# A change to a kernel

A Trainium2 kernel in raw Bass. Each change is traced through the code before it is run; then its result is given, and at the end why.

## The inputs

From the reference program:

~~~python
D_MODEL = 2048
BATCH = 1
SEQ = 256
DEPTH = 1
D_MIX = D_MODEL
C_CONV = D_MIX // 2
HEAD_DIM = 64
N_HEADS = (D_MIX - C_CONV) // HEAD_DIM
N_KV = 2
GROUP = N_HEADS // N_KV
ATTN_W = N_HEADS * HEAD_DIM
KV_W = N_KV * HEAD_DIM
CONV_WIDTH = 31
WINDOW = 128
BLOCK = 128
LN_EPS = 1e-5
NEG_INF = -1e30
DEEPNORM_ALPHA = (2 * DEPTH) ** 0.25
DEEPNORM_BETA = (8 * DEPTH) ** -0.25
SPLIT_SIZES = (C_CONV, C_CONV, C_CONV, ATTN_W, KV_W, KV_W, ATTN_W)
D_IN = sum(SPLIT_SIZES)
SPLIT_POINTS = tuple(int(p) for p in np.cumsum(SPLIT_SIZES)[:-1])
MEM_LEN = 256
EPS = 1e-6
NEG = -1e30
BIG = 1e30
NSA_HEADS = 8
NSA_KV_HEADS = 2
NSA_GROUP = NSA_HEADS // NSA_KV_HEADS
NSA_DK = 128
NSA_DV = 128
CMP_LEN = 32
CMP_STRIDE = 16
CMP_HIDDEN = 256
SEL_BLOCK = 64
SEL_TOP = 16
WINDOW_2 = 512
NSA_QBLOCK = 64
GLA_HEADS = 4
GLA_DK = 128
GLA_DV = 256
GLA_GATE_RANK = 16
GLA_GATE_NORM = 16.0
GLA_CHUNK = 64
D_MIX_2 = NSA_HEADS * NSA_DV + GLA_HEADS * GLA_DV
MEM_HEADS = 4
MEM_DH = 128
def setup_inputs(seed=0):
    out = dict(first_inputs(seed))
    for name, value in second_inputs(seed + 1).items():
        if name != "x":
            out[name + "_2"] = value
    return out
def setup_inputs(seed=0):
    import zlib
    import numpy as np
    out = dict(_drawn_inputs(seed))
    spreads = {}
    factors = {'b_in': 7.48,
     'conv_b': 6.968,
     'conv_ln_g': 2.712,
     'conv_ln_b': 8.0,
     'sinks': 8.0,
     'g_q_2': 2.92,
     'g_kc_2': 7.798,
     'g_ks_2': 5.559,
     'g_kw_2': 5.297,
     'b_gk_2': 3.714,
     'g_gla_out_2': 3.132,
     'g_cross_2': 8.0,
     'g_mem_2': 8.0,
     'g_cq_2': 8.0,
     'g_ck_2': 8.0,
     'g_ffn_2': 8.0}
    for name, (base, spread) in spreads.items():
        noise = np.random.default_rng([zlib.crc32(name.encode()), seed]).standard_normal(out[name].shape)
        drawn = base * np.exp(spread * noise) if base else spread * noise
        out[name] = jnp.asarray(drawn.astype(out[name].dtype))
    for name, factor in factors.items():
        out[name] = (out[name] * factor).astype(out[name].dtype)
    return out
~~~

## The kernel

This version passes the check below. Parts that the changes do not touch are left out, as marked.

~~~python
from contextlib import ExitStack
import concourse.bass as bass
from concourse import mybir
P = 128
ALU = mybir.AluOpType
ACT = mybir.ActivationFunctionType
F32 = mybir.dt.float32
F32R = mybir.dt.float32r
I32 = mybir.dt.int32
U8 = mybir.dt.uint8
AX_X = mybir.AxisListType.X
T = 256
TT = T // P
D = 2048
KT = D // P
NG = 512
STEP = 2
CHUNK = 4
LEAD = 3
NSLOT = 4
NRAW = 4
C = 1024
TAPS = 31
HEADS = 16
HD = 64
KVH = 2
# ... lines 27 to 30 left out
QH = 8
DK = 128
# ... lines 33 to 36 left out
MH = 4
# ... lines 38 to 43 left out
def stack_kernel(nc, a, out):
    w_in, w_out, w_in2, w_out2 = a["w_in"][0], a["w_out"][0], a["w_in_2"][0], a["w_out_2"][0]
    groups = []
    def group(name, w, col, n, kt=KT, k0=0, x0=0, opens=True, closes=True):
        groups.append(dict(name=name, w=w, col=col, n=n, kt=kt, k0=k0, x0=x0, opens=opens, closes=closes))
# ... lines 49 to 62 left out
    group("mk", a["w_ck_2"][0], 0, NG)
    for name, col, n in (("ncmp", 1024, 512), ("nq0", 0, 512), ("nq1", 512, 512), ("nslc", 1536, 512),
                         ("nwin", 2048, 512), ("glq0", 2560, 280), ("lq1", 2840, 256),
                         ("lar0", 4632, 272), ("lk", 3096, 512), ("lv0", 3608, 512), ("lv1", 4120, 512),
                         ("lr1", 4904, 512), ("lr2", 5416, 256)):
        group(name, w_in2, col, n)
    output_groups("w2o", w_out2)
    group("mq", a["w_cq_2"][0], 0, NG)
    group("mv", a["w_cv_2"][0], 0, NG)
    for j in range(4):
        group(f"co{j}", a["w_co_2"][0], NG * j, NG, kt=4)
    PARTS = ((0, 6), (6, 5))
    for part, (g0, n) in enumerate(PARTS):
# ... lines 76 to 83 stand in the diff
        g["i"], g["s0"], g["ns"] = i, at_step, g["kt"] // STEP
        at_step += g["ns"]
        if g["opens"]:
            g["pair"], g["turn"] = opened % 2, opened // 2
            opened += 1
        else:
            first_half = G[g["name"] + "first"]
            g["pair"], g["turn"] = first_half["pair"], first_half["turn"]
    compress_after = [("nq0", 5), ("nq1", 0), ("nq1", 3), ("nq1", 6),
                      ("nslc", 1), ("nslc", 4), ("nslc", 7), ("nwin", 2)]
# ... lines 94 to 117 left out
    with ExitStack() as ctx:
        def sem(name):
            return ctx.enter_context(nc.semaphore(name))
# ... lines 121 to 125 left out
        def put(name, kib, shape, dt=F32):
            return place(name, at0 + kib, shape, dt)
# ... lines 128 to 142 left out
        ident = const("ident", [P, P])
# ... lines 144 to 147 left out
        convw = const("convw", [P, 8, 32])
# ... lines 149 to 163 left out
        ps_m = [ctx.enter_context(nc.psum_tensor(f"ps_m{i}", [P, NG], F32)) for i in range(4)]
        s_raw = [sem(f"raw_landed{i}") for i in range(NRAW)]
        s_first = [sem(f"first_k_tiles_landed{k}") for k in range(STEP)]
# ... lines 167 to 197 left out
        def raw_view(s):
            c, n = chunk_of_step[s], step_cols[s]
            half = (s - chunks[c]["step"]) * STEP * n
# ... lines 201 to 203 left out
        def evacuated(e, g, later=None):
            e.wait_ge(s_free[pair_of(g)], TT * (g["turn"] + 1) + plus(later, TT))
        def psum_ready(e, g, later=None):
            e.wait_ge(s_used, g["s0"] + g["ns"] + plus_steps(later))
# ... lines 208 to 220 left out
        def build_pe(pe, name, src, before=None, only=None, later=None):
# ... lines 222 to 271 left out
        def A(buf, k0=0):
# ... lines 273 to 279 left out
        def gemm(pe, g, j, opH, opL, before=None, later=None, used=1, each=None):
# ... lines 281 to 288 left out
            for k in range(STEP):
# ... lines 290 to 292 left out
                first, final = g["opens"] and kk == 0, g["closes"] and kk == g["kt"] - 1
# ... lines 294 to 321 left out
        def gemm_T(pe, g, j, before=None):
# ... lines 323 to 328 left out
            for k in range(STEP):
# ... lines 330 to 336 left out
                first, final = kk == 0, kk == g["kt"] - 1
# ... lines 338 to 345 left out
        def split_hi(act, s, later=None):
# ... lines 347 to 354 left out
            if s >= NSLOT:
                act.wait_ge(s_used, s - NSLOT + 1 + plus_steps(later))
            act.copy(step_view(hi, s), raw_view(s)).then_inc(s_hi, 1)
        def split_lo(dve, s, later=None):
# ... lines 359 to 368 left out
            if s >= NSLOT:
                dve.wait_ge(s_used, s - NSLOT + 1 + plus_steps(later))
# ... lines 371 to 381 left out
        hT = put("hT", 136, [P, 8, T + TAPS - 1])
        cT = put("cT", 145.25, [P, 8, T])
# ... lines 384 to 414 left out
        s_cols = sem("param_columns_in_psum")
        s_colsb = sem("param_columns_ready")
        s_stga = sem("staged_through_act")
        s_pad = sem("conv_input_padded")
        s_conv = sem("conv_taps")
        s_tap0 = sem("conv_first_tap")
# ... lines 421 to 431 left out
        s_lns = sem("conv_ln_sums")
# ... lines 433 to 440 left out
        s_lng = sem("conv_gated")
        s_ych = sem("y_conv_hi")
        s_ycl = sem("y_conv_lo")
# ... lines 444 to 502 left out
        colq = stat[:, 37:38]
        mean_ln = stat[:, 38:40]
# ... lines 505 to 511 stand in the diff
        keysL = [put("keysL0", 160, [P, 8, T], F32R), put("keysL1", 112, [P, 8, T], F32R)]
        keys = put("keys", 132, [P, TT, MH * DK])
        sq_m = put("sq_m", 128, [P, D])
# ... lines 515 to 535 left out
        s_gul = sem("hidden_operand_lo")
# ... lines 537 to 569 left out
        s_csc = sem("cmp_scores")
# ... lines 571 to 594 left out
        s_mem = sem("mem_squares_landed")
# ... lines 596 to 599 left out
        s_back = sem("memory_operand_and_keys_back")
        kept_hi = nc.dram_tensor("kept_hi", (P, KT, T), F32R, kind="Internal").ap()
        kept_lo = nc.dram_tensor("kept_lo", (P, KT, T), F32R, kind="Internal").ap()
# ... lines 603 to 609 stand in the diff
        @block.sync
        def _(sp):
            def load(c, src=None, later=None):
                ch = chunks[c]
                if c >= NRAW:
                    old = chunks[c - NRAW]
                    if old["step"] is None:
                        sp.wait_ge(s_direct, old["direct"] + 1)
                    else:
                        sp.wait_ge(s_lo, old["step"] + 2 + plus_steps(later))
                dst = raw[:, c % NRAW, :ch["k"] * ch["n"]].rearrange("p (k n) -> p k n", k=ch["k"])
                if "halves" in ch:
                    for ks, landed in (((0, 1), s_first[0]), ((1, STEP), s_first[1]), ((STEP, CHUNK), s_raw[0])
                                       ) if c == 0 else (((0, CHUNK), s_raw[c % NRAW]),):
                        for h in range(2):
                            sp.dma_start(dst[:, slice(*ks), h * T:(h + 1) * T], ch["halves"][h][:, slice(*ks), :]
                                         ).then_inc(landed, 16)
                else:
                    sp.dma_start(dst, ch["src"] if src is None else src).then_inc(s_raw[c % NRAW], 16)
# ... lines 629 to 634 stand in the diff
                    sp.dma_start(w_gk2[:], a["w_gk2_2"][0]).then_inc(s_p2, 16)
                    for i, w in enumerate(("w_ck2_2", "w_cv2_2")):
                        sp.dma_start(w_c2[:, i], a[w][0].rearrange("(k p) n -> p k n", p=P)).then_inc(s_p2, 16)
                if c < 4:
                    sp.dma_start(x[:, :, c * NG:(c + 1) * NG],
                                 a["x"][0].rearrange("(t p) d -> p t d", p=P)[:, :, c * NG:(c + 1) * NG]
                                 ).then_inc(s_x[c], 16)
                if g is not None and g["name"] in bias_groups and c == g["c0"]:
                    i = bias_groups.index(g["name"])
                    if 2 <= i < 5:
                        evacuated(sp, G[bias_groups[i - 2]])
                    if i >= 5:
                        sp.wait_ge(bias_used, i - 4)
# ... lines 648 to 651 left out
                if g is not None and g["name"] in ("wo3", "mk") and c == g["c0"]:
                    i = ("wo3", "mk").index(g["name"])
                    sp.wait_ge(s_pv, HEADS)
                    sp.wait_ge(s_sqs, TT)
                    sp.dma_start(ln_rows[:, i, :], a[("ln_g", "ln_b")[i]][0].partition_broadcast(P)).then_inc(s_lnr, 16)
            def load_groups(names, it):
                two = [G[name] for name in names]
                steps = sum(g["ns"] for g in two)
                for g in two:
                    w = g["w"].rearrange("(k p) n -> p k n", p=P)
                    for c in range(g["kt"] // CHUNK):
                        k = g["k0"] + CHUNK * c
                        further = NG if names[0].startswith("fg") else 2 * NG
                        load(g["c0"] + c, w[:, k:k + CHUNK, bass.ds(g["col"] + it * further, NG)], (it, steps))
            for part, (g0, n) in enumerate(PARTS):
                with sp.Fori(0, n) as it:
                    load_groups((f"fg{g0}", f"fu{g0}"), it)
                if n * 2 % NRAW == 0:
# ... lines 670 to 676 stand in the diff
                evacuated(sp, G[f"fd1{j}"])
                sp.dma_start(rows[:, :, j * NG:(j + 1) * NG], x[:, :, j * NG:(j + 1) * NG]).then_inc(s_out, 16)
            for t in range(TT):
                for h in range(2):
                    c = slice(3 * NG + h * T, 3 * NG + (h + 1) * T)
                    sp.wait_ge(s_tail, TT * t + h + 1)
                    sp.dma_start(rows[:, t, c], x[:, t, c]).then_inc(s_out, 16)
            sp.wait_ge(s_out, 7 * 16)
# ... lines 685 to 689 left out
        def _(pool):
# ... lines 691 to 739 left out
            pool.memset(hT[:, :, 0:TAPS - 1], 0.0).then_inc(s_pad, 1)
            window_mask()
            for u in range(HEADS // 2):
# ... lines 743 to 748 left out
                                   ).then_inc(s_pw, 16)
                pool.wait_ge(s_pw, 16 * 4 * (u + 1))
                if u >= 2:
# ... lines 752 to 763 stand in the diff
                pool.dma_start(kept_lo[:, 8 * h:8 * h + 8, :], keysL[h][:]).then_inc(s_kept, 16)
            layer_two_constants()
            evacuated(pool, G["mk"])
# ... lines 767 to 769 left out
            pool.wait_ge(s_yn2, 2 * QH)
# ... lines 771 to 773 left out
            pool.wait_ge(s_xl, built("y2", KT))
# ... lines 775 to 790 left out
        after_kv = G["kv"]["s0"] + 8
        KT_AT = after_kv + 2
        pair_slot = {after_kv + 4 + 3 * u: u for u in range(HEADS // 2)}
        SM, EX, TB, PV, NM = 1, 2, 3, 10, 13
        GATE = [G["ag1"]["s0"] + 5, G["ga0"]["s0"] + 7]
        LN = G["ga1"]["s0"] + 6
        first_wo = G["wo0first"]["s0"]
# ... lines 798 to 810 stand in the diff
                pe.transpose(ps_m[2][:, 0:NCOL], param_rows[0:NCOL, :], ident[0:NCOL, 0:NCOL])
                pe.transpose(ps_m[2][:, NCOL:197], pe_rows[:, :], ident[0:96, 0:96]).then_inc(s_cols, 1)
                for c in range(8):
                    last = pe.transpose(ps_m[3][:, 32 * c:32 * c + TAPS], cw_rows[:, c * P:(c + 1) * P],
                                        ident[0:TAPS, 0:TAPS])
                last.then_inc(s_cols, 1)
            def k_T():
                evacuated(pe, G["kv"])
                pe.wait_ge(s_colsb, 2)
                for h in range(KVH):
                    for t in range(TT):
                        last = pe.transpose(ps_m[2][:, h * T + t * P:h * T + (t + 1) * P],
                                            k_dup[:, t, h].rearrange("p a b -> p (a b)"), ident[:])
# ... lines 824 to 856 left out
                    if p - PV - h in pair_slot:
                        pv(pair_slot[p - PV - h], h)
            def channel_parts(i, src):
# ... lines 860 to 866 stand in the diff
                for c in range(8):
                    q = 32 * (c % 4)
                    last = pe.matmul(ps_m[1][q:q + 32, 0:T], ones[:, 0:32], src[:, c, :], start=(c < 4), stop=(c >= 4),
                                     tile_position=(0, q))
                last.then_inc(s_lns, 1)
            def channel_mean(i):
                pe.wait_ge(s_lnw, 1)
                pe.wait_ge(s_lnp, i + 1)
                pe.matmul(ps_m[2 * i][:, 0:T], wsum[:], ln_part[:], start=True, stop=True).then_inc(s_lns, 1)
# ... lines 876 to 903 left out
            def before_wo(g):
                def wait(j):
                    if g["name"] == "wo0first":
                        pe.wait_ge(s_xl, built("yattn", 2 * j + 2))
                    if g["name"] == "wo0":
                        pe.wait_ge(s_ycl, j + 1)
# ... lines 910 to 946 left out
            def direct(n):
                i, c = divmod(n, 4)
                if n == 0:
                    pe.wait_ge(s_xl, built("h", KT))
# ... lines 951 to 974 left out
            def compressed_v():
                pe.wait_ge(s_t2c, t2[0])
                for kv in range(KVH):
                    for hk in range(2):
                        last = pe.matmul(ps_m[1][:, (1 + kv) * P:(2 + kv) * P],
# ... lines 980 to 993 stand in the diff
                    pe.wait_ge(s_c2v, 2)
                    pe.wait_ge(s_t2c, t2[0])
                else:
                    pe.wait_ge(s_cyn, i)
                pe.matmul(ps_m[1][:], pTc[:, t, kv, :], vc_bd[:, kv].rearrange("p r d -> p (r d)"), start=True,
                          stop=True).then_inc(s_cpv, 1)
            def scores2(u):
                br, h = divmod(u, QH)
# ... lines 1002 to 1017 left out
            def pv2(u):
                br, h = divmod(u, QH)
                v_, kv = (vs, vw)[br], h // 4 * DK
# ... lines 1021 to 1042 left out
            def level_products(i):
                bank = ps_m[2 + i % 2]
                if i == 0:
                    pe.wait_ge(s_t2c, t2[0])
                    pe.wait_ge(s_yn2, 2 * QH)
                    pe.wait_ge(s_pTc2, 2 * QH)
# ... lines 1049 to 1105 left out
            for g in groups[18:31]:
                for j in range(g["ns"]):
# ... lines 1108 to 1128 left out
                    if here == ("nslc", 5):
                        nq_T(6)
                    if here == ("nslc", 6):
# ... lines 1132 to 1139 stand in the diff
                    if here == ("nwin", 6):
                        compressed_v()
                    if here == ("glq0", 0):
                        rows_T([pc[:, t, 4 * kv:4 * kv + 4, :].rearrange("p h n -> p (h n)") for t in range(TT) for kv in range(KVH)], 6)
# ... lines 1144 to 1183 left out
            for g in groups[31:37]:
                for j in range(g["ns"]):
                    gemm(pe, g, j, y_operand(y2H, aH[:, 8:]), y_operand(y2L, aL[:, 8:]),
                         (lambda j: pe.wait_ge(s_xl, built("y2", g["x0"] + 2 * j + 2)))
# ... lines 1188 to 1222 left out
            for g in groups[37:39]:
                for j in range(g["ns"]):
# ... lines 1225 to 1242 left out
                    if here == ("mq", 7):
                        pe.wait_ge(s_xl, built("hq", KT))
# ... lines 1245 to 1277 left out
            def gate_up(i, hidden=None, later=None):
                for g in (G[f"fg{i}"], G[f"fu{i}"]):
                    for j in range(g["ns"]):
# ... lines 1281 to 1283 left out
                        if g["name"] == "fg0" and j < 4:
                            hf_T([j + 4])
            for part, (g0, n) in enumerate(PARTS):
# ... lines 1287 to 1297 stand in the diff
                    if t == 1:
                        last.then_inc(s_used, 1)
                if t == 0:
                    last.then_inc(s_last, 1)
        @block.scalar
        def _(act):
# ... lines 1304 to 1306 left out
            def silu_gate(j):
                evacuated(act, G[f"ag{j}"])
                act.activation(stg[:], stg[:], ACT.Silu).then_inc(s_stga, 1)
            def conv_gate(j):
                g = G[f"cm{j}"]
                psum_ready(act, g)
                act.wait_ge(s_colsb, 1)
                if j >= 2:
                    evacuated(act, G[f"cm{j - 2}"])
# ... lines 1316 to 1319 left out
            def first_tap(j):
                evacuated(act, G[f"cm{j}"])
                act.wait_ge(s_pad, 1)
                act.wait_ge(s_colsb, 2)
# ... lines 1324 to 1329 stand in the diff
                for ct in range(4):
                    last = act.activation(dst(ct), ps_g[pair_of(g)][ct // 2][:, (ct % 2) * T:(ct % 2 + 1) * T], func,
                                          bias=cols[:, b + ct:b + ct + 1])
                    if ct % 2:
# ... lines 1334 to 1348 left out
            def part_copy(i):
                act.wait_ge(s_lns, 2 * i + 1)
# ... lines 1351 to 1357 left out
            def conv_hi(q):
                act.wait_ge(s_lng, q + 1)
                act.copy(aH[:, 8 + 2 * q:10 + 2 * q, :], cT[:, 2 * q:2 * q + 2, :]).then_inc(s_ych, 1)
# ... lines 1361 to 1366 left out
            for g in groups[:17]:
                for j in range(g["ns"]):
# ... lines 1369 to 1374 left out
                    split_hi(act, p + LEAD)
                    for c in range(4):
                        if p == G[f"cm{c}"]["s0"] + 8:
# ... lines 1378 to 1383 stand in the diff
                        act.activation(mem_rows[:, t, :], mem_rows[:, t, :], ACT.Square, accum_out=ss_m[:, t:t + 1]
                                       ).then_inc(s_sqs, 1)
                        act.wait_ge(s_sqs, t + 1)
                    if here == ("q1", 0):
                        columns("q0", lambda ct: qT[:, ct, :], ACT.Identity, BQ)
                    if here == ("kv", 0):
                        columns("q1", lambda ct: qT[:, 4 + ct, :], ACT.Identity, BQ + 4)
# ... lines 1391 to 1450 left out
            def row_squares(part, c0, c1):
                act.wait_ge(s_xn, 4 + part)
                for t in range(TT):
                    if part or t:
                        act.wait_ge(s_act, 2 * part + t)
# ... lines 1456 to 1489 left out
            def level_exp(i):
                act.wait_ge(s_gE, i)
                act.activation(E[i % 2][:], E[i % 2][:], ACT.Exp, scale=1.0 / 16.0).then_inc(s_gX, 1)
# ... lines 1493 to 1498 left out
            def log_sigmoid(part):
# ... lines 1500 to 1502 left out
                elif part == 1:
                    act.wait_ge(s_z, 1)
                    act.activation(QK[1][:], QK[1][:], ACT.Exp, scale=-1.0).then_inc(s_z, 1)
# ... lines 1506 to 1508 left out
            def nsa_squares(n):
                t, h = divmod(n, QH)
                if n == 0:
                    act.wait_ge(s_yn2, 2 * QH)
# ... lines 1513 to 1666 left out
            def exps3(u):
                act.wait_ge(s_sm3, u + 1)
                for t in range(TT):
                    last = act.activation(sS3[:, u, t, :], head_bank(u)[:, t * T:(t + 1) * T], ACT.Exp,
                                          scale=ss_cq[:, t * MH + u:t * MH + u + 1], bias=mx3[:, u, t:t + 1],
# ... lines 1672 to 1719 left out
            def gate_up(i, hidden=None, at=None, later=None):
# ... lines 1721 to 1728 left out
                for j in range(8):
# ... lines 1730 to 1732 left out
                    if j == 0:
# ... lines 1734 to 1736 left out
                        if i >= 1:
                            evacuated(act, G[f"fu{i - 1}"], later)
                        for t in range(TT):
                            act.activation(sg[:, t, :], ps_g[pair_of(g)][t][:], ACT.Silu, scale=ss_x3[:, t:t + 1]
                                           ).then_inc(s_free[pair_of(g)], 1)
            for part, (g0, n) in enumerate(PARTS):
# ... lines 1743 to 1749 stand in the diff
                    split_hi(act, first + j)
                    if j == 6:
                        hidden_hi(g0 + n - 1, A(guH, 4 * (n - 1)))
                first += turn
                with act.Fori(0, steps // turn) as it:
                    for j in range(turn):
                        split_hi(act, first + j, (it, turn))
                for j in range(steps // turn * turn, steps):
                    split_hi(act, first + j)
        @block.vector
        def _(dve):
# ... lines 1761 to 1764 left out
            split_to = [0]
            def keep_up(p):
                for q in range(split_to[0], p + LEAD + 1):
                    split_lo(dve, q)
                    split_to[0] = q + 1
# ... lines 1770 to 1773 left out
            dve.wait_ge(s_cols, 1)
            dve.tensor_copy(cols[:], ps_m[2][:, 0:197]).then_inc(s_colsb, 1)
            dve.wait_ge(s_cols, 2)
            dve.tensor_copy(convw[:, :, 0:TAPS], ps_m[3][:, 0:256].rearrange("p (c k) -> p c k", c=8)[:, :, 0:TAPS]
                            ).then_inc(s_colsb, 1)
# ... lines 1779 to 1791 left out
            def evac_gate(j):
# ... lines 1793 to 1795 left out
                for t in range(TT):
                    dve.tensor_tensor(stg[:, t, :], ps_g[pair_of(g)][t][:], b, ALU.add).then_inc(s_free[pair_of(g)], 1)
            def conv_input(j):
                g = G[f"cm{j}"]
                psum_ready(dve, g)
                dve.wait_ge(s_stga, j + 1)
                for c in range(2):
                    ct = 2 * j + c
                    dve.scalar_tensor_tensor(out=hT[:, ct, TAPS - 1:], in0=ps_g[pair_of(g)][0][:, c * T:(c + 1) * T],
# ... lines 1805 to 1825 stand in the diff
                    dve.wait_ge(s_pool, WINDOW_CONSTS)
                    link(dve.tensor_scalar(nsk[:], sinks[:], -1.0, None, ALU.mult))
# ... lines 1828 to 1830 left out
                for h in range(2):
                    last = dve.scalar_tensor_tensor(out=sS[:, b + h, :], in0=ps_m[h][:, 0:3 * P], scalar=HD ** -0.5,
                                                    in1=mask1[:], op0=ALU.mult, op1=ALU.add)
                link(last)
                two = mx[:, 2 * u:2 * u + 2, :]
                dve.tensor_reduce(two[:, :, 0], sS[:, b:b + 2, 0:P], AX_X, ALU.max, negate=True)
                link(dve.tensor_reduce(two[:, :, 1], sS[:, b:b + 2, P:], AX_X, ALU.max, negate=True))
# ... lines 1838 to 1845 left out
            def normalize(u):
                two = slice(2 * u, 2 * u + 2)
# ... lines 1848 to 1859 left out
            def center(h):
                dve.wait_ge(s_lns, 2)
# ... lines 1862 to 1864 left out
            def conv_rstd():
                dve.wait_ge(s_lns, 4)
                dve.tensor_scalar(rstd_sb[:], ps_m[2][:, 0:T], LN_EPS, None, ALU.add).then_inc(s_lnv, 1)
                dve.wait_ge(s_lnt, 1)
                link(dve.reciprocal(rstd_sb[:], rstd_sb[:]))
            def conv_scale(q):
                two = cT[:, 2 * q:2 * q + 2, :]
                dve.tensor_tensor(two, two, rstd_sb[:].unsqueeze(1).to_broadcast([P, 2, T]), ALU.mult).then_inc(s_lnx, 1)
            def conv_gated(q):
                evacuated(dve, G["ga0" if q < 2 else "ga1"])
                dve.wait_ge(s_lny, q + 1)
                two = cT[:, 2 * q:2 * q + 2, :]
                dve.tensor_tensor(two, two, gT[:, 2 * q:2 * q + 2, :], ALU.mult).then_inc(s_lng, 1)
            def conv_lo(q):
# ... lines 1879 to 1897 stand in the diff
                b = bias_slot(dve, "kv")
                for t in range(TT):
                    src = ps_g[pair_of(g)][t]
                    for d in range(2):
                        dve.tensor_tensor(k_dup[:, t, :, d, :], src[:, 0:P].rearrange("p (k d) -> p k d", k=KVH),
                                          b[:, 0:P].rearrange("p (k d) -> p k d", k=KVH), ALU.add)
                    dve.tensor_tensor(v_sb[:, t, :], src[:, P:2 * P], b[:, P:2 * P], ALU.add
                                      ).then_inc(s_free[pair_of(g)], 1)
            for p in range(8, LN + 11):
                keep_up(p)
                for c in range(4):
                    if p == G[f"cm{c}"]["s0"] + 8:
# ... lines 1910 to 1923 left out
                    if p == GATE[h] + 5:
                        build_dve(dve, "yattn", A(yaH), A(yaL), only=range(2 * h, 2 * h + 2))
# ... lines 1926 to 1932 stand in the diff
                if p == LN + 5:
                    conv_rstd()
                    conv_scale(0)
                    conv_scale(1)
                if p == LN + 6:
# ... lines 1938 to 1940 left out
                if p == LN + 7:
                    conv_gated(1)
                    conv_lo(0)
                if p == LN + 8:
                    conv_gated(2)
                    conv_lo(1)
                    conv_gated(3)
                if p == LN + 9:
# ... lines 1949 to 1958 stand in the diff
                              memB[:, 2 * u:2 * u + 2, :].rearrange("p k t -> p (k t)")).then_inc(s_memt, 1)
            def mem_lo(u):
# ... lines 1961 to 2006 left out
            def variance(ap, n, eps=EPS):
                dve.tensor_scalar(ap, ap, 1.0 / n, eps, ALU.mult, ALU.add).then_inc(s_var, 1)
            first = G["mk"]["s0"]
# ... lines 2010 to 2112 left out
            link(dve.tensor_reduce(ss_c, sq_c[:], AX_X, ALU.add))
            variance(ss_c, DK)
            keep_up(G["nslc"]["s0"] + 4)
            rooted(ss_c)
            dve.tensor_scalar(kcn[:], kcn[:], ss_c, None, ALU.mult).then_inc(s_t2s, 1)
            keep_up(G["nwin"]["s0"])
# ... lines 2119 to 2125 stand in the diff
                last = dve.scalar_tensor_tensor(out=pc[:, :, h, 0:NCMP], in0=distc[:, :, 0:NCMP],
                                                scalar=2.0 ** -(h + 1), in1=src[:, :, h, 0:NCMP], op0=ALU.mult,
                                                op1=ALU.add)
# ... lines 2129 to 2132 left out
            dve.tensor_tensor(pcv, pcv, mxc.unsqueeze(2).to_broadcast([P, TT * QH, NCMP]), ALU.subtract).then_inc(s_csm, 1)
            keep_up(G["nwin"]["s0"] + 6)
            dve.wait_ge(s_cexp, 1)
            link(dve.tensor_reduce(denc, pcv, AX_X, ALU.add))
# ... lines 2137 to 2139 left out
            dve.tensor_tensor(pcv, pcv, rc.unsqueeze(2).to_broadcast([P, TT * QH, NCMP]), ALU.mult).then_inc(s_t2s, 1)
# ... lines 2141 to 2170 left out
            def normalize2(u):
# ... lines 2172 to 2175 left out
                if br == 1:
                    dve.wait_ge(s_yn2, u - QH + 1)
# ... lines 2178 to 2182 left out
            for i in range(4):
                t, kv = i // KVH, i % KVH
# ... lines 2185 to 2221 left out
            dve.wait_ge(s_yn2, 2 * QH)
# ... lines 2223 to 2282 left out
            dve.tensor_tensor(yn[:], yn[:], ss_n.rearrange("p (t h) -> p t h", t=TT).unsqueeze(3).to_broadcast(
                [P, TT, QH, DK]), ALU.mult).then_inc(s_y2n, 1)
# ... lines 2285 to 2320 left out
            def residual(name, later=None):
# ... lines 2322 to 2324 left out
                for t in range(TT):
                    c = x[:, t, bass.ds(j * NG + plus(later, 2 * NG), NG)]
                    dve.tensor_tensor(c, c, ps_g[pair_of(g)][t][:], ALU.add).then_inc(s_free[pair_of(g)], 1)
# ... lines 2328 to 2433 left out
            def gate_up(i, hidden=None, at=None, later=None):
# ... lines 2435 to 2451 left out
                evacuated(dve, g, later)
# ... lines 2453 to 2455 left out
            def hidden_lo(i, src_hi, dst, later=None):
# ... lines 2457 to 2460 left out
                                             src_hi(2 * h, 2).rearrange("p k t -> p (k t)").bitcast(F32), ALU.subtract)
                last.then_inc(s_gul, 1)
            for part, (g0, n) in enumerate(PARTS):
# ... lines 2464 to 2470 stand in the diff
                    g = G[f"fd{part}{i}"]
                    keep_up(g["s0"] + g["ns"] - 1)
                    if g["name"] != "fd13":
                        residual(f"fd{part}{i}")
            for t in range(TT):
# ... lines 2476 to 2479 left out
                for h in range(2):
                    c = slice(3 * NG + h * T, 3 * NG + (h + 1) * T)
                    dve.tensor_tensor(x[:, t, c], x[:, t, c], ps_g[pair_of(g)][t][:, h * T:(h + 1) * T], ALU.add
# ... lines 2483 to 2503 left out
~~~

## The check

Each version is built for the chip and then run in the instruction-level simulator with its race detector on. The run must end, and the outputs must be finite and agree with the reference within bounds. A version can fail by a data race, a semaphore race, a deadlock, NaN or inf, wrong values, a read of memory that it has not written, or a refusal by the build. The simulator fills memory that was never written with NaN and refuses most reads of bytes that still belong to an earlier tile.

## Change 1, to the kernel above

~~~diff
--- before.py
+++ after.py
@@ -76,8 +76,18 @@
         for j in range(g0, g0 + n):
             group(f"fg{j}", a["w_gu_2"][0], NG * j, NG)
             group(f"fu{j}", a["w_gu_2"][0], FF + NG * j, NG)
-        for j in range(4):
-            group(f"fd{part}{j}", a["w_down_2"][0], NG * j, NG, kt=4 * n, k0=4 * g0)
+        if part == 0:
+            for j in range(4):
+                group(f"fd{part}{j}", a["w_down_2"][0], NG * j, NG, kt=4 * n, k0=4 * g0)
+        else:
+            early, late = 4 * (n - 1), 4
+            group("fd10first", a["w_down_2"][0], 0, NG, kt=early, k0=4 * g0, closes=False)
+            group("fd11first", a["w_down_2"][0], NG, NG, kt=late, k0=4 * g0, closes=False)
+            group("fd10", a["w_down_2"][0], 0, NG, kt=late, k0=4 * g0 + early, x0=early, opens=False)
+            group("fd11", a["w_down_2"][0], NG, NG, kt=early, k0=4 * g0 + late, x0=late, opens=False)
+            for j in (2, 3):
+                group(f"fd{part}{j}", a["w_down_2"][0], NG * j, NG, kt=4 * n, k0=4 * g0)
+    down = (("fd00", "fd01", "fd02", "fd03"), ("fd10first", "fd11first", "fd10", "fd11", "fd12", "fd13"))
     at_step = opened = 0
     G = {g["name"]: g for g in groups}
     for i, g in enumerate(groups):
@@ -505,7 +515,7 @@
         ss_parts = stat[:, 29:33].rearrange("p (a t) -> p a t", a=2)
         memB = put("memB", 128, [P, KT, T])
         memT0 = put("memT0", 118, [P, 2, T])
-        mem_rows = put("mem_rows", 190, [P, TT, D])
+        mem_rows = put("mem_rows", 112, [P, TT, D])
         mH = put("mH", 144, [P, KT, T], F32R)
         mL = put("mL", 181.75, [P, KT, T], F32R)
         keysH = put("keysH", 144, [P, KT, T], F32R)
@@ -603,7 +613,18 @@
         kept_keys = nc.dram_tensor("kept_keys", (P, TT, MH * DK), F32, kind="Internal").ap()
         def keys_lo(k, n):
             return keysL[k // 8][:, k % 8:k % 8 + n, :]
-        conv_units = 8 * (TAPS - 1)
+        conv_units = []
+        for j in range(4):
+            for m in range(TAPS // 2):
+                if m:
+                    conv_units.append(("add", j, 2 * m + 1, None))
+                conv_units += [("tap", j, 2 * m + 2, c) for c in range(2)]
+            conv_units.append(("join", j, None, None))
+        product_at = [i for i, u in enumerate(conv_units) if u[0] == "add"]
+        acc = put("acc", 132, [P, 2, 2, T])
+        prod = put("prod", 203.75, [P, 2, 2, T])
+        s_acc = sem("conv_second_sum_begun")
+        s_prod = sem("conv_products")
         def memT(k, n):
             return memT0[:, k:k + n, :] if k < 2 else memB[:, k - 2:k - 2 + n, :]
         n_dve = [0]
@@ -629,6 +650,7 @@
             for c, ch in enumerate(chunks[:G["fg0"]["c0"]]):
                 g = ch["group"]
                 if g is not None and g["name"] == "q0" and c == g["c0"]:
+                    sp.wait_ge(s_cols, 2)
                     sp.dma_start(mem_rows[:], a["mem_2"][0].rearrange("(t p) d -> p t d", p=P)).then_inc(s_memr, 16)
                 if g is not None and g["name"] == "nq1" and c == g["c0"]:
                     sp.wait_ge(bias_used, 4)
@@ -670,7 +692,7 @@
                     with sp.Fori(0, 2) as it:
                         load_groups((f"fd{part}0", f"fd{part}1"), it)
                 else:
-                    for c in range(G[f"fd{part}0"]["c0"], G[f"fd{part}3"]["c0"] + n):
+                    for c in range(G[down[part][0]]["c0"], G[f"fd{part}3"]["c0"] + n):
                         load(c)
             rows = out[0].rearrange("(t p) d -> p t d", p=P)
             for j in range(3):
@@ -752,12 +774,18 @@
                     pool.wait_ge(s_pv, 2 * u - 2)
                 pool.dma_start(pT[:, u % 2].rearrange("p x t -> p (x t)"),
                                turned1[u % 2].rearrange("b r x q c -> (b r) (x q c)")).then_inc(s_pr, 16)
-            pool.wait_ge(s_ycl, 4)
-            for b in range(4):
-                for s in range(2 * 4):
-                    pool.dma_start(memB[32 * b:32 * b + 32, :, 32 * s:32 * s + 32],
-                                   a["mem_2"][0][32 * s:32 * s + 32, :].rearrange("c (k b r) -> b c k r", k=KT, b=4)[b]
-                                   ).then_inc(s_mem, 16)
+            for half in (1, 0):
+                if half == 1:
+                    pool.wait_ge(s_lns, 3)
+                else:
+                    pool.wait_ge(s_lng, 4)
+                    pool.wait_ge(s_conv, len(conv_units))
+                ks = slice(8 * half, 8 * half + 8)
+                for b in range(4):
+                    for s in range(2 * 4):
+                        pool.dma_start(memB[32 * b:32 * b + 32, ks, 32 * s:32 * s + 32],
+                                       a["mem_2"][0][32 * s:32 * s + 32, :].rearrange(
+                                           "c (k b r) -> b c k r", k=KT, b=4)[b, :, ks]).then_inc(s_mem, 16)
             pool.wait_ge(s_xl, built("mem", KT))
             pool.dma_start(kept_hi, keysH[:]).then_inc(s_kept, 16)
             for h in range(2):
@@ -798,13 +826,28 @@
         nsa_units = {3 + 2 * u if u < 7 else 10 + u: u for u in range(2 * QH)}
         gla_units = {("w2o1first", 1): (4, 5), ("w2o1first", 2): (6,), ("w2o1first", 3): (7,)}
         y2_units = {3: (0,), 4: (1,), 6: (2, 3)}
+        def conv_rate(p):
+            kv = G["kv"]["s0"]
+            if 9 <= p < kv or G["ag1"]["s0"] <= p < LN:
+                return 3
+            return 2 if after_kv <= p < G["ag1"]["s0"] else 0
+        conv_slot, placed = {}, 0
+        for p in range(9, LN + 1):
+            n = len(conv_units) - placed if p == LN else min(conv_rate(p), len(conv_units) - placed)
+            conv_slot[p] = range(placed, placed + n)
+            placed += n
         @block.tensor
         def _(pe):
             pe.wait_ge(s_pool, 2)
+            def keep_busy(n):
+                for _ in range(n):
+                    pe.matmul(ps_m[3][:, 0:P], ident[:], ident[:], start=True, stop=True)
             def x_T(us):
                 build_pe(pe, "x", lambda k, t: x[:, t, k * P:(k + 1) * P],
                          lambda u: pe.wait_ge(s_x[u // 2], 16), only=us)
+            keep_busy(8)
             x_T([0, 1])
+            keep_busy(3)
             def param_columns():
                 pe.wait_ge(s_par, N_PAR)
                 pe.wait_ge(s_xl, built("x", KT))
@@ -860,7 +903,7 @@
                 if i == 0:
                     pe.wait_ge(s_pool, WINDOW_CONSTS)
                     pe.wait_ge(s_xl, built("yattn", 8))
-                    pe.wait_ge(s_conv, conv_units)
+                    pe.wait_ge(s_conv, len(conv_units))
                 else:
                     pe.wait_ge(s_lnp, 1)
                     pe.wait_ge(s_lnq, 2)
@@ -980,14 +1023,15 @@
                                          hidTv[:, hk, kv].rearrange("p r n -> p (r n)"), w_c2[:, 1, hk, :],
                                          start=(hk == 0), stop=(hk == 1))
                 last.then_inc(s_c2, 1)
-            def cmp_scores():
-                for t in range(TT):
-                    for h in range(QH):
-                        kv = h // 4
+            def cmp_scores(heads):
+                for h in heads:
+                    kv = h // 4
+                    for t in range(TT):
                         last = pe.matmul(ps_m[3][:, (t * QH + h) * 16:(t * QH + h) * 16 + NCMP],
                                          nqT[:, h, t * P:(t + 1) * P], kcT15[:, kv * NCMP:(kv + 1) * NCMP],
                                          start=True, stop=True)
-                last.then_inc(s_csc, 1)
+                if heads[-1] == QH - 1:
+                    last.then_inc(s_csc, 1)
             def cmp_pv(i):
                 t, kv = i // KVH, i % KVH
                 if i == 0:
@@ -1132,8 +1176,9 @@
                         rows_T([kcn[:, :]], 4)
                     if here == ("nwin", 0):
                         pe.wait_ge(s_t2c, t2[0])
-                        cmp_scores()
-                    if here == ("nwin", 1):
+                    if g["name"] == "nwin" and j < 4:
+                        cmp_scores((2 * j, 2 * j + 1))
+                    if here == ("nwin", 2):
                         stg_heads(0, 5)
                     if here == ("nwin", 4):
                         hid_T(1)
@@ -1287,11 +1332,12 @@
                 gate_up(g0)
                 with pe.Fori(0, n - 1) as it:
                     gate_up(g0 + 1, hidden=g0, later=(it, 2 * KT // STEP))
-                for i in range(4):
-                    g = G[f"fd{part}{i}"]
-                    for j in range(g["ns"] - (NSLOT if g["name"] == "fd13" else 0)):
+                for name in down[part]:
+                    g = G[name]
+                    for j in range(g["ns"] - (NSLOT if name == "fd13" else 0)):
                         gemm(pe, g, j, A(guH), A(guL),
-                             (lambda j: pe.wait_ge(s_gul, g0 + j // 2 + 1)) if i == 0 else None)
+                             (lambda j: pe.wait_ge(s_gul, g0 + (g["x0"] // STEP + j) // 2 + 1))
+                             if name in ("fd00", "fd10first", "fd10") else None)
             for t in range(TT):
                 for j in range(g["ns"] - NSLOT, g["ns"]):
                     last = gemm_half(pe, g, j, A(guH), A(guL), t)
@@ -1324,6 +1370,25 @@
                 for ct in (2 * j, 2 * j + 1):
                     act.activation(cT[:, ct, :], hT[:, ct, 0:T], ACT.Identity, scale=convw[:, ct, 0:1],
                                    bias=cols[:, CB + ct:CB + ct + 1]).then_inc(s_tap0, 1)
+                if j >= 2:
+                    act.wait_ge(s_conv, conv_units.index(("join", j - 2, None, None)) + 1)
+                for c in range(2):
+                    last = act.activation(acc[:, j % 2, c, :], hT[:, 2 * j + c, 1:1 + T], ACT.Copy,
+                                          scale=convw[:, 2 * j + c, 1:2])
+                last.then_inc(s_acc, 1)
+            def products(p):
+                for i in conv_slot.get(p, ()):
+                    if i not in product_at:
+                        continue
+                    n, (_, j, tap, _) = product_at.index(i), conv_units[i]
+                    if tap == 3:
+                        evacuated(act, G[f"cm{j}"])
+                    if n >= 2:
+                        act.wait_ge(s_conv, product_at[n - 2] + 1)
+                    for c in range(2):
+                        last = act.activation(prod[:, n % 2, c, :], hT[:, 2 * j + c, tap:tap + T], ACT.Copy,
+                                              scale=convw[:, 2 * j + c, tap:tap + 1])
+                    last.then_inc(s_prod, 1)
             def columns(name, dst, func, b):
                 g = G[name]
                 psum_ready(act, g)
@@ -1378,6 +1443,7 @@
                             conv_gate(c)
                         if p == G[f"cm{c}"]["s0"] + 9:
                             first_tap(c)
+                    products(p + 1)
                     if here in (("q0", 5), ("q0", 7)):
                         t = (j - 5) // 2
                         act.wait_ge(s_memr, 16)
@@ -1743,7 +1809,7 @@
                 gate_up(g0)
                 with act.Fori(0, n - 1) as it:
                     gate_up(g0 + 1, g0, it * (NG // P), (it, 2 * KT // STEP))
-                first = G[f"fd{part}0"]["s0"] + LEAD
+                first = G[down[part][0]]["s0"] + LEAD
                 turn = NRAW * CHUNK // STEP
                 steps = min(4 * 2 * n, n_steps - first) - turn
                 for j in range(turn):
@@ -1805,21 +1871,32 @@
                                              scalar=cols[:, BCV + ct:BCV + ct + 1],
                                              in1=stg[:, j % 2, c * T:(c + 1) * T], op0=ALU.add, op1=ALU.mult
                                              ).then_inc(s_free[pair_of(g)], 1)
-            conv_order = [(j, k, c) for j in range(4) for k in range(1, TAPS) for c in range(2)]
-            conv_at = [0]
-            def conv(n):
-                for j, k, c in conv_order[conv_at[0]:conv_at[0] + n]:
-                    i = conv_at[0]
-                    conv_at[0] += 1
-                    ct = 2 * j + c
-                    if k == 1:
-                        dve.wait_ge(s_tap0, ct + 1)
-                        if c == 0:
-                            evacuated(dve, G[f"cm{j}"])
+            def conv(p):
+                for i in conv_slot.get(p, ()):
+                    kind, j, tap, c = conv_units[i]
+                    two, second = cT[:, 2 * j:2 * j + 2, :], acc[:, j % 2]
+                    if kind == "tap":
+                        ct = 2 * j + c
+                        if tap == 2:
+                            dve.wait_ge(s_tap0, ct + 1)
+                            if c == 0:
+                                evacuated(dve, G[f"cm{j}"])
+                        else:
+                            dve.wait_ge(s_conv, i - 2)
+                        dve.scalar_tensor_tensor(out=cT[:, ct, :], in0=hT[:, ct, tap:tap + T],
+                                                 scalar=convw[:, ct, tap:tap + 1], in1=cT[:, ct, :],
+                                                 op0=ALU.mult, op1=ALU.add).then_inc(s_conv, 1)
+                    elif kind == "add":
+                        n = product_at.index(i)
+                        dve.wait_ge(s_prod, n + 1)
+                        if tap == 3:
+                            dve.wait_ge(s_acc, j + 1)
+                        else:
+                            dve.wait_ge(s_conv, i - 2)
+                        dve.tensor_tensor(second, second, prod[:, n % 2], ALU.add).then_inc(s_conv, 1)
                     else:
-                        dve.wait_ge(s_conv, i - 1)
-                    dve.scalar_tensor_tensor(out=cT[:, ct, :], in0=hT[:, ct, k:k + T], scalar=convw[:, ct, k:k + 1],
-                                             in1=cT[:, ct, :], op0=ALU.mult, op1=ALU.add).then_inc(s_conv, 1)
+                        dve.wait_ge(s_conv, i)
+                        dve.tensor_tensor(two, two, second, ALU.add).then_inc(s_conv, 1)
             def softmax(u):
                 b = 2 * (u % 2)
                 if u == 0:
@@ -1879,19 +1956,6 @@
                 dve.wait_ge(s_ych, q + 1)
                 dve.tensor_tensor(aL[:, 8 + 2 * q:10 + 2 * q, :], cT[:, 2 * q:2 * q + 2, :],
                                   aH[:, 8 + 2 * q:10 + 2 * q, :].bitcast(F32), ALU.subtract).then_inc(s_ycl, 1)
-            def conv_share(p):
-                kv, rate = G["kv"]["s0"], 0
-                if 9 <= p < kv:
-                    rate = 4
-                elif kv <= p < after_kv:
-                    rate = 1
-                elif after_kv <= p < after_kv + 4:
-                    rate = 3
-                elif after_kv <= p < G["ag1"]["s0"]:
-                    rate = 2
-                elif G["ag1"]["s0"] <= p < LN:
-                    rate = 4
-                conv(min(rate, conv_units - conv_at[0]))
             def kv_evac():
                 g = G["kv"]
                 psum_ready(dve, g)
@@ -1926,7 +1990,7 @@
                 if p == GATE[1] - 1:
                     dve.memset(wsum[:], 1.0 / (32 * C)).then_inc(s_lnw, 1)
                 if p == LN:
-                    conv(conv_units - conv_at[0])
+                    conv(p)
                 if p == LN + 2:
                     center(0)
                     center(1)
@@ -1949,10 +2013,11 @@
                     conv_lo(2)
                 if p == LN + 10:
                     conv_lo(3)
-                conv_share(p)
+                if p < LN:
+                    conv(p)
             def mem_T(u):
                 if u == 0:
-                    dve.wait_ge(s_mem, 16 * 4 * 8)
+                    dve.wait_ge(s_mem, 16 * 2 * 4 * 8)
                 else:
                     dve.wait_ge(s_memt, u)
                 dve.transpose(memT(2 * u, 2).rearrange("p k t -> p (k t)"),
@@ -2119,7 +2184,7 @@
             kv_rows(0, "nslc", vs)
             keep_up(G["nwin"]["s0"] + 2)
             gla_masks()
-            keep_up(G["nwin"]["s0"] + 3)
+            keep_up(G["nwin"]["s0"] + 5)
             dve.wait_ge(s_csc, 1)
             src = ps_m[3][:, 0:256].rearrange("p (t h n) -> p t h n", t=TT, h=QH)
             for h in range(QH):
@@ -2464,7 +2529,7 @@
                 gate_up(g0)
                 with dve.Fori(0, n - 1) as it:
                     gate_up(g0 + 1, g0, it * (NG // P), (it, 2 * KT // STEP))
-                split_to[0] = G[f"fd{part}0"]["s0"] + LEAD
+                split_to[0] = G[down[part][0]]["s0"] + LEAD
                 keep_up(split_to[0] + 6 - LEAD)
                 hidden_lo(g0 + n - 1, A(guH, 4 * (n - 1)), A(guL, 4 * (n - 1)))
                 for i in range(4):
~~~

### Trace

1. Hunks in order.
   - Group list: part 1's down projection is split into fd10first, fd11first, fd10, fd11, fd12, fd13.
   - `mem_rows` moves from 190 to 112 KiB.
   - `conv_units` becomes a list. `acc` (132 KiB), `prod` (203.75 KiB), `s_acc` and `s_prod` are new.
   - sync waits `s_cols` 2 before the `mem_rows` load. The part 1 loads start at `down[part][0]`.
   - The Pool loads of `memB` go in halves, 1 then 0, on `s_lns`, `s_lng` and `s_conv`.
   - `conv_rate` and `conv_slot` are new. PE gets `keep_busy` on `ps_m[3]`.
   - `cmp_scores` is spread over nwin 0 to 3, and `stg_heads(0, 5)` moves to nwin 2.
   - PE's down loop follows `down`.
   - ScalarE gets the tap 1 product in `first_tap` and a new `products(p + 1)`.
   - VectorE's `conv` follows the list. The `s_mem` target is rewritten, and the wait for `s_csc` comes after a later `keep_up`.

2. Down groups. PARTS[1] is (6, 5), so early = 16 and late = 4. fd10first covers k-tiles 24..39 and fd10 covers 40..43 with x0 = 16. fd11first covers 24..27 and fd11 covers 28..43 with x0 = 4. Steps are 8+2+2+8+10+10 = 40, the old 4×10. Closing groups find `G[g["name"] + "first"]`, and both names exist.

3. `s_gul` waits. fd10first at j = 0 waits 7, and at j = 7 waits 10. fd10 at j = 0 and 1 waits 6 + (8+j)//2 + 1 = 11, the last hidden block. fd11first reads k-tiles 0..3, already covered by fd10first's waits, and fd11 follows fd10 in the queue. VectorE's `keep_up(split_to[0] + 6 - LEAD)` comes before the last `hidden_lo`. It splits up to step s0+9, which needs s0+6 steps used. Those are fd10first j = 0..5, whose waits reach 9, and ten counts exist by then. No cycle arises.

4. Does the conv list cover every tap? Per j there are taps 2,2; then add 3, taps 4,4; up to add 29, taps 30,30; then a join. That is 2 + 14·3 + 1 = 45 units, 180 in all. Tap 0 is in `cT` and tap 1 in `acc`. Each of the 31 taps appears once.

5. Chains inside VectorE. Unit 3 (tap 4, c 0) follows unit 0 and waits `s_conv` ≥ 1. Unit 4 follows unit 1 and waits 2. Add unit 5 follows add unit 2 and waits 3. The last tap 30 of j = 0 is unit 43, follows unit 40 and waits 41. The join, unit 44, waits 44. These are right. `acc[j % 2]` is rewritten after `join` j-2, and `prod[n % 2]` after add n-2.

6. Can ScalarE and VectorE block each other? At step p ScalarE has done `split_hi(p + LEAD)` before `products(p + 1)`. VectorE can then reach conv(p). With three units per slot at most one add falls in a slot, so add n-2 lies in slot p or earlier. Only a crowded LN slot could lock. The rates 3, 2, 3 appear to place 180 units before LN, but the group order is in lines left out, so the count is not complete.

7. First trip of `products`. `conv_slot` begins at 9, and `conv_rate(9)` is 3, so slot 9 holds units 0, 1, 2. Unit 2 is ("add", 0, 3). The call is `products(p + 1)`, so ScalarE issues this product at p = 8. `first_tap(0)` runs at `p == G["cm0"]["s0"] + 9`, which is p = 9 with cm0 at step 0. Group cm0 first fits both the conv start at 9 and the waits. So the product goes before `first_tap(0)`.

8. What does that product read? It reads `hT[:, 0..1, 3:259]` and `convw[:, ct, 3:4]`. Columns 3..29 are padding, written by `pool.memset(hT[:, :, 0:TAPS - 1], 0.0).then_inc(s_pad, 1)`. Columns 30 on come from VectorE's `conv_input(0)`. The new code waits only `evacuated(act, G["cm0"])`, since n = 0 skips the `s_conv` wait.

9. Does `evacuated` carry the padding? It waits `s_free`, which `conv_input` increments on VectorE. `conv_input` waits `psum_ready` and `s_stga`, and `s_stga` comes from `conv_gate`, which waits `s_colsb` 1 in its printed lines. None of them waits `s_pad`. PE's `s_pool` 2 stands for constants made before this memset. `first_tap` carries its own `act.wait_ge(s_pad, 1)`, and that wait is now one step too late in ScalarE's queue. `convw` fares better: VectorE copies it before `conv_input` on its FIFO queue, so `s_free` stands behind it. For the padding no printed wait orders Pool's write before ScalarE's read. Lines 1369 to 1374 and 1779 to 1791 are left out and could hold one, but none is visible.

10. `memB`. It spans 128..144 KiB. Half 1 covers 136..144, over `hT`; `s_lns` 3 follows the PE wait on `s_conv` 180, so the taps are done. Half 0 covers 128..136, over `acc`, and waits `s_conv` 180 and `s_lng` 4. The DMAs number 2·4·8 = 64, so 1024 counts, which matches `16 * 2 * 4 * 8`. The slice `[b, :, ks]` gives 32×8×32 on both sides.

11. `mem_rows` at 112..128 shares bytes with `memT0` (118..120), written much later, after VectorE has consumed `s_prod` counts that ScalarE gave after q0's squares. Its wait on `s_cols` 2 suggests parameter rows lie there; their placement is left out. `prod` ends at 203.75 + 4 = 207.75 KiB above `at0`, and that total cannot be formed.

12. `keep_busy` writes `ps_m[3]` with fp32 ident after `s_pool` 2. `build_pe`'s bank is left out. The later transposes into `ps_m[3]` are on the same engine. `cmp_scores` visits heads (0,1)..(6,7), and `s_csc` rises once, after head 7. The later `keep_up` to nwin+5 needs steps through nwin+4 used; `hid_T(1)` at nwin 4 is left out.

13. Weighing: every counted chain closes except the ScalarE product at p = 8, which reads `hT` padding ahead of the only printed `s_pad` wait. Its values would probably be right in time, since Pool's memset is early, but the race detector needs an order. The forecast is a data race between Pool's memset and ScalarE's first product. The doubt rests on the left-out lines.

Verdict before the run: it fails with a data race (chance of passing: 27 in 100).

### Result

The version failed with a data race.

~~~text
RaceCondition: Single-core race (core 0)
READ(hT_76) without proper synchronization with prior op WRITE(hT_76) which is Pool instruction #30, but this READ is only synchronized with Pool instructions through #7.
Prior Instruction I-866 :  PL Memset out=[dt.float32@hT_76_set:[[2288, 128], [286, 8], [1, 30]]] mode=Const constant=0  update:S[conv_input_padded]++1
Current Instruction I-9619 : ACT Activation wait:S[pair0_evacuated]>=2 out=[dt.float32@prod_173_set:[[1024, 128], [1, 256]]] in=[dt.float32@hT_76_set+3:[[2288, 128], [1, 256]], 0, dt.float32@convw_59_set+3:[[256, 128], [1, 1]], 0] func=ActivationFunctionType.Copy 
~~~

## Trying a fix

Step 9 found it. Pool #30, I-866, writes columns 0 to 29 of `hT_76` and raises `conv_input_padded`; Activation I-9619 reads from column 3 after waiting `pair0_evacuated` 2, which orders Pool only through #7. The product needs its own `s_pad` wait, as `first_tap` has.

~~~diff
--- before.py
+++ after.py
@@ -1383,4 +1383,5 @@
                     n, (_, j, tap, _) = product_at.index(i), conv_units[i]
                     if tap == 3:
+                        act.wait_ge(s_pad, 1)
                         evacuated(act, G[f"cm{j}"])
                     if n >= 2:
~~~

The wait puts the memset before the first product, and later products follow it in ScalarE's queue. No count or buffer changes. Pool raises `s_pad` straight from the memset, likely without needing ScalarE's step 8, so a deadlock is improbable. The remaining risk is a second fault that this one hid, in the moved `mem_rows`, the placement of `prod` and `acc`, or the later reading of `ps_m[3]`; these partly rest on left-out lines. Chance of passing: 77 in 100.

The patched version passed the check.

The pass confirms the cause: one wait on the memset's own increment cures the fault, gives up no part of the change and adds no order beyond the one missing. The forecast's remark on Pool's progress rested on left-out lines. The moved `mem_rows`, `acc` and `prod` passed only together with the rest; the patched version was not run on a chip.

## Why change 1 failed

In the kernel before the change, VectorE's taps waited on `s_tap0`, which ScalarE raised after its own `s_pad` wait, so the padding was ordered through that count. The rule, that separate engines are ordered only by semaphores, comes from the Trainium skill's architecture overview. A chip could read stale padding too; that the memset would usually land first is likely, but not run.

The trace in hindsight. The forecast was right, by the right cause. Steps 7 to 9 decided it. The recount agrees: 2 + 14·3 + 1 = 45 units per j, 180 in all; 64 loads give 1024. Step 7 took cm0 to start at step 0 from the fit of the waits, and step 9 left lines 1369 to 1374 and 1779 to 1791 open; the message settles that no hidden wait covers the padding. Steps 6, 11 and 12 partly rested on left-out lines, and the patched version's pass supports them in the simulator only. That pass also bears out step 9 on `convw`: the check found `s_free` enough to order the copy before the product.

To carry over. When part of a computation moves to another engine, list every writer of the bytes it reads, padding included. Check that each writer is ordered before the first new read in that engine's queue, for example by a wait on its own semaphore, through a chain of waits, as `s_tap0` carried the padding to VectorE, or by a wait on the increment of a later compute instruction of the writer's engine, as `s_free` carries `convw`. Take special care when the new work is issued a step ahead of the function that holds the wait.
